# Second-layer output-gate modulation (ada columns 26 and 27) moved from a Vector multiply chain in the expert phase to Tensor-engine row products during attention

A Trainium2 kernel in raw Bass, reviewed for correctness before it was run.

## The reference

~~~python
import jax, jax.numpy as jnp
from jax import lax
import numpy as np
D_MODEL = 1024
BATCH = 1
SEQ = 256
DEPTH = 2
N_A_LAYERS = DEPTH // 2
N_B_LAYERS = DEPTH - N_A_LAYERS
N_DENSE = (DEPTH + 1) // 2
N_MOE = DEPTH // 2
D_RNN = D_MODEL
RNN_BLOCKS = 8
RNN_BLOCK_W = D_RNN // RNN_BLOCKS
CONV_W = 4
LRU_C = 8.0
HEAD_DIM = 64
N_Q_HEADS = D_MODEL // HEAD_DIM
N_KV_HEADS = 4
GROUP = N_Q_HEADS // N_KV_HEADS
WINDOW = 128
BLOCK = 128
ROPE_THETA = 10000.0
D_FF = 3 * D_MODEL
N_EXPERTS = 8
TOP_K = 2
D_FF_EXPERT = 7 * D_MODEL // 2
EPS = 1e-6
F32 = jnp.float32
kernel_name = "hybrid_rglru_yoco_swa_sink_moe"
def rms_norm(x, g):
    x32 = x.astype(F32)
    y = x32 * lax.rsqrt(jnp.mean(x32 * x32, axis=-1, keepdims=True) + EPS)
    return (y * g.astype(F32)).astype(x.dtype)
def modulate(x, g, shift, scale):
    return rms_norm(x, g) * (1 + scale[:, None, :]) + shift[:, None, :]
def rope_tables(positions, dtype):
    inv = ROPE_THETA ** (-jnp.arange(0, HEAD_DIM, 2, dtype=F32) / HEAD_DIM)
    ang = positions.astype(F32)[..., None] * inv
    return jnp.cos(ang)[:, :, None, :].astype(dtype), jnp.sin(ang)[:, :, None, :].astype(dtype)
def rotary(x, cos, sin):
    x1, x2 = jnp.split(x, 2, axis=-1)
    return jnp.concatenate([x1 * cos - x2 * sin, x2 * cos + x1 * sin], axis=-1)
def rglru_mixer(h, w_in, conv_w, conv_b, gx_w, gx_b, ga_w, ga_b, lam, w_out):
    bsz, seq, _ = h.shape
    xb, yb = jnp.split(h @ w_in, 2, axis=-1)
    xp = jnp.pad(xb, ((0, 0), (CONV_W - 1, 0), (0, 0)))
    xc = conv_b + xp[:, 0:seq] * conv_w[0]
    for k in range(1, CONV_W):
        xc = xc + xp[:, k:k + seq] * conv_w[k]
    xblk = xc.reshape(bsz, seq, RNN_BLOCKS, RNN_BLOCK_W)
    r_gate = jax.nn.sigmoid((jnp.einsum('bsnc,ncd->bsnd', xblk, ga_w).reshape(bsz, seq, D_RNN) + ga_b).astype(F32))
    i_gate = jax.nn.sigmoid((jnp.einsum('bsnc,ncd->bsnd', xblk, gx_w).reshape(bsz, seq, D_RNN) + gx_b).astype(F32))
    log_a = -LRU_C * r_gate * jax.nn.softplus(-lam.astype(F32))
    a = jnp.exp(log_a)
    b = jnp.sqrt(-jnp.expm1(2.0 * log_a)) * (i_gate * xc.astype(F32))
    def combine(left, right):
        a1, b1 = left
        a2, b2 = right
        return a1 * a2, a2 * b1 + b2
    _, hs = lax.associative_scan(combine, (a, b), axis=1)
    return (hs.astype(h.dtype) * jax.nn.gelu(yb)) @ w_out
def band_mask(nblk):
    n = jnp.arange(nblk)[:, None, None]
    i = jnp.arange(BLOCK)[None, :, None]
    j = jnp.arange(2 * BLOCK)[None, None, :]
    s = n * BLOCK - BLOCK + j
    d = n * BLOCK + i - s
    return (d >= 0) & (d < WINDOW) & (s >= 0)
def shared_kv(x, c_act, kv_norm, kv_ada_w, kv_ada_b, w_kv, k_norm, cos, sin):
    bsz, seq, _ = x.shape
    shift, scale = jnp.split(c_act @ kv_ada_w + kv_ada_b, 2, axis=-1)
    h = modulate(x, kv_norm, shift, scale)
    k, v = jnp.split(h @ w_kv, 2, axis=-1)
    k = k.reshape(bsz, seq, N_KV_HEADS, HEAD_DIM)
    v = v.reshape(bsz, seq, N_KV_HEADS, HEAD_DIM)
    k = rotary(rms_norm(k, k_norm), cos, sin)
    nblk = seq // BLOCK
    def to_windows(t):
        tb = t.reshape(bsz, nblk, BLOCK, N_KV_HEADS, HEAD_DIM).transpose(1, 0, 2, 3, 4)
        prev = jnp.concatenate([jnp.zeros_like(tb[:1]), tb[:-1]], axis=0)
        return jnp.concatenate([prev, tb], axis=2)
    return to_windows(k), to_windows(v)
def swa_sink_attention(h, w_q, q_norm, sinks, w_o, k_win, v_win, mask, cos, sin):
    bsz, seq, _ = h.shape
    nblk = seq // BLOCK
    q = (h @ w_q).reshape(bsz, seq, N_Q_HEADS, HEAD_DIM)
    q = rotary(rms_norm(q, q_norm), cos, sin)
    qb = q.reshape(bsz, nblk, BLOCK, N_KV_HEADS, GROUP, HEAD_DIM).transpose(1, 0, 2, 3, 4, 5)
    sink = sinks.astype(F32).reshape(N_KV_HEADS, GROUP)
    scale = HEAD_DIM ** -0.5
    def block_attn(args):
        qi, ki, vi, mi = args
        s = jnp.einsum('bqkgd,bskd->bkgqs', qi, ki).astype(F32) * scale
        s = jnp.where(mi[None, None, None], s, -jnp.inf)
        sink_col = jnp.broadcast_to(sink[None, :, :, None, None], s.shape[:-1] + (1,))
        p = jax.nn.softmax(jnp.concatenate([s, sink_col], axis=-1), axis=-1)[..., :-1]
        return jnp.einsum('bkgqs,bskd->bqkgd', p.astype(vi.dtype), vi)
    o = lax.map(block_attn, (qb, k_win, v_win, mask))
    o = o.transpose(1, 0, 2, 3, 4, 5).reshape(bsz, seq, N_Q_HEADS * HEAD_DIM)
    return o @ w_o
def swiglu(h, w_gu, w_down):
    g, u = jnp.split(h @ w_gu, 2, axis=-1)
    return (jax.nn.silu(g) * u) @ w_down
def moe_swiglu(h, w_router, w_gu, w_down):
    bsz, seq, d = h.shape
    t = h.reshape(-1, d)
    logits = (t @ w_router).astype(F32)
    top_v, top_i = lax.top_k(logits, TOP_K)
    top_w = jax.nn.softmax(top_v, axis=-1)
    gates = jnp.sum(jax.nn.one_hot(top_i, N_EXPERTS, dtype=F32) * top_w[..., None], axis=1)
    out = jnp.zeros_like(t)
    for e in range(N_EXPERTS):
        out = out + gates[:, e:e + 1].astype(t.dtype) * swiglu(t, w_gu[e], w_down[e])
    return out.reshape(bsz, seq, d)
def setup_inputs(seed: int = 0) -> dict:
    key = jax.random.key(seed)
    ks = iter(jax.random.split(key, 40))
    nrm = lambda shape, s: jax.random.normal(next(ks), shape, F32) * s
    gain = lambda shape: 1.0 + 0.05 * jax.random.normal(next(ks), shape, F32)
    D = D_MODEL
    x = nrm((BATCH, SEQ, D), 1.0)
    c = nrm((BATCH, D), 1.0)
    offs = jax.random.randint(next(ks), (BATCH, 1), 0, 1024, dtype=jnp.int32)
    positions = (offs + jnp.arange(SEQ, dtype=jnp.int32)[None, :]).astype(jnp.int32)
    ada_w = nrm((DEPTH, D, 6 * D), 0.1 * D ** -0.5)
    ada_b = nrm((DEPTH, 6 * D), 0.02)
    mix_norm = gain((DEPTH, D))
    ffn_norm = gain((DEPTH, D))
    a_w_in = nrm((N_A_LAYERS, D, 2 * D_RNN), D ** -0.5)
    a_conv_w = nrm((N_A_LAYERS, CONV_W, D_RNN), CONV_W ** -0.5)
    a_conv_b = nrm((N_A_LAYERS, D_RNN), 0.02)
    a_gx_w = nrm((N_A_LAYERS, RNN_BLOCKS, RNN_BLOCK_W, RNN_BLOCK_W), RNN_BLOCK_W ** -0.5)
    a_gx_b = nrm((N_A_LAYERS, D_RNN), 0.02)
    a_ga_w = nrm((N_A_LAYERS, RNN_BLOCKS, RNN_BLOCK_W, RNN_BLOCK_W), RNN_BLOCK_W ** -0.5)
    a_ga_b = nrm((N_A_LAYERS, D_RNN), 0.02)
    u = jax.random.uniform(next(ks), (N_A_LAYERS, D_RNN), F32, 0.9, 0.999)
    sig = u ** (1.0 / LRU_C)
    a_lambda = jnp.log(sig) - jnp.log1p(-sig)
    a_w_out = nrm((N_A_LAYERS, D_RNN, D), D_RNN ** -0.5)
    kv_norm = gain((D,))
    kv_ada_w = nrm((D, 2 * D), 0.1 * D ** -0.5)
    kv_ada_b = nrm((2 * D,), 0.02)
    w_kv = nrm((D, 2 * N_KV_HEADS * HEAD_DIM), D ** -0.5)
    k_norm = gain((HEAD_DIM,))
    b_w_q = nrm((N_B_LAYERS, D, N_Q_HEADS * HEAD_DIM), D ** -0.5)
    b_q_norm = gain((N_B_LAYERS, HEAD_DIM))
    b_sinks = nrm((N_B_LAYERS, N_Q_HEADS), 1.0)
    b_w_o = nrm((N_B_LAYERS, N_Q_HEADS * HEAD_DIM, D), (N_Q_HEADS * HEAD_DIM) ** -0.5)
    f_w_gu = nrm((N_DENSE, D, 2 * D_FF), D ** -0.5)
    f_w_down = nrm((N_DENSE, D_FF, D), D_FF ** -0.5)
    m_router = nrm((N_MOE, D, N_EXPERTS), D ** -0.5)
    m_w_gu = nrm((N_MOE, N_EXPERTS, D, 2 * D_FF_EXPERT), D ** -0.5)
    m_w_down = nrm((N_MOE, N_EXPERTS, D_FF_EXPERT, D), D_FF_EXPERT ** -0.5)
    return {"x": x, "c": c, "positions": positions, "ada_w": ada_w, "ada_b": ada_b,
            "mix_norm": mix_norm, "ffn_norm": ffn_norm, "a_w_in": a_w_in, "a_conv_w": a_conv_w,
            "a_conv_b": a_conv_b, "a_gx_w": a_gx_w, "a_gx_b": a_gx_b, "a_ga_w": a_ga_w,
            "a_ga_b": a_ga_b, "a_lambda": a_lambda, "a_w_out": a_w_out, "kv_norm": kv_norm,
            "kv_ada_w": kv_ada_w, "kv_ada_b": kv_ada_b, "w_kv": w_kv, "k_norm": k_norm,
            "b_w_q": b_w_q, "b_q_norm": b_q_norm, "b_sinks": b_sinks, "b_w_o": b_w_o,
            "f_w_gu": f_w_gu, "f_w_down": f_w_down, "m_router": m_router, "m_w_gu": m_w_gu,
            "m_w_down": m_w_down}
def reference(x, c, positions, ada_w, ada_b, mix_norm, ffn_norm, a_w_in, a_conv_w, a_conv_b,
              a_gx_w, a_gx_b, a_ga_w, a_ga_b, a_lambda, a_w_out, kv_norm, kv_ada_w, kv_ada_b,
              w_kv, k_norm, b_w_q, b_q_norm, b_sinks, b_w_o, f_w_gu, f_w_down, m_router,
              m_w_gu, m_w_down):
    cos, sin = rope_tables(positions, x.dtype)
    c_act = jax.nn.silu(c)
    mask = band_mask(x.shape[1] // BLOCK)
    k_win = None
    v_win = None
    for l in range(DEPTH):
        mod = c_act @ ada_w[l] + ada_b[l]
        sh1, sc1, g1, sh2, sc2, g2 = jnp.split(mod, 6, axis=-1)
        if l < N_A_LAYERS:
            h = modulate(x, mix_norm[l], sh1, sc1)
            y = rglru_mixer(h, a_w_in[l], a_conv_w[l], a_conv_b[l], a_gx_w[l], a_gx_b[l],
                            a_ga_w[l], a_ga_b[l], a_lambda[l], a_w_out[l])
        else:
            if l == N_A_LAYERS:
                k_win, v_win = shared_kv(x, c_act, kv_norm, kv_ada_w, kv_ada_b, w_kv, k_norm, cos, sin)
            bi = l - N_A_LAYERS
            h = modulate(x, mix_norm[l], sh1, sc1)
            y = swa_sink_attention(h, b_w_q[bi], b_q_norm[bi], b_sinks[bi], b_w_o[bi],
                                   k_win, v_win, mask, cos, sin)
        x = x + (1 + g1[:, None, :]) * y
        h = modulate(x, ffn_norm[l], sh2, sc2)
        if l % 2 == 0:
            y = swiglu(h, f_w_gu[l // 2], f_w_down[l // 2])
        else:
            y = moe_swiglu(h, m_router[l // 2], m_w_gu[l // 2], m_w_down[l // 2])
        x = x + (1 + g2[:, None, :]) * y
    return x
_drawn_inputs = setup_inputs
def setup_inputs(seed=0):
    import zlib
    import numpy as np
    out = dict(_drawn_inputs(seed))
    spreads = {}
    factors = {'a_gx_b': 4.029, 'a_ga_b': 19.016, 'b_sinks': 21.918, 'k_norm': 3.33, 'b_q_norm': 8.0}
    for name, (base, spread) in spreads.items():
        noise = np.random.default_rng([zlib.crc32(name.encode()), seed]).standard_normal(out[name].shape)
        drawn = base * np.exp(spread * noise) if base else spread * noise
        out[name] = __import__('jax').numpy.asarray(drawn.astype(out[name].dtype))
    for name, factor in factors.items():
        out[name] = (out[name] * factor).astype(out[name].dtype)
    return out
~~~

## The kernel before

This version passed the check below.

Parts that the change does not touch are left out, as marked.

~~~python
import math
from contextlib import ExitStack
import concourse.bass as bass
from concourse import mybir
F32 = mybir.dt.float32
I32 = mybir.dt.int32
F32R = mybir.dt.float32r
BF16 = mybir.dt.bfloat16
ALU = mybir.AluOpType
ACT = mybir.ActivationFunctionType
AX = mybir.AxisListType
P = 128
D = 1024
SEQ = 256
KC = D // P
NB = SEQ // P
D_FF = 3 * D
FE = 7 * D // 2
E = 8
HD = 64
NH = D // HD
NKV = 4
EPS = 1e-6
LRU_C = 8.0
CAP = 96
NBLK = -(-SEQ // CAP)
RING = 7
WB = 4
SLOT = 4096
UC = 512
PAIRS_DENSE = D_FF // (2 * P)
TB = 32
TBLKS = CAP // TB
SW = 1024
SUPERS = -(-FE // SW)
UNITS = 2 * SUPERS + 4 * (SUPERS - 1) + 1
NEG = -1e30
TWO_PI = (6.28125, 0.0019350051879882812, 3.019916050561733e-07)
# ... lines 39 to 44 left out
def build(nc, x, c, positions, inv_freq, ada_w, ada_b, mix_norm, ffn_norm, a_w_in, a_conv_w, a_conv_b,
# ... lines 46 to 48 left out
    with ctx:
        def sb(name, shape, dt=F32):
            return ctx.enter_context(nc.sbuf_tensor(name, shape, dt))
        def sem(name):
            return ctx.enter_context(nc.semaphore(name))
        ring = [sb(f"ring{i}", [P, SLOT]) for i in range(RING)]
        xT = sb("xT", [P, KC, SEQ])
        A = sb("A", [P, KC, SEQ])
# ... lines 57 to 101 left out
        psum = ctx.enter_context(nc.psum_tensor("psum", [P, 8, 512], F32))
        bank = [psum[:, i, :] for i in range(8)]
        with ExitStack() as region:
            def shared(name, shape, dt=F32):
                return region.enter_context(nc.sbuf_tensor(name, shape, dt))
            H = shared("H", [P, KC, SEQ])
            G = shared("G", [P, KC, SEQ])
            B = shared("B", [P, KC, SEQ])
            C = shared("C", [P, KC, SEQ])
            Dd = shared("Dd", [P, KC, SEQ])
            dup = shared("dup", [P, 1024])
            spare = shared("spare", [P, 1024])
            rtmp = shared("rtmp", [P, UC])
            kT = shared("kT", [P, NKV, SEQ])
            vt = shared("vt", [P, NB, NKV * HD])
            sqb = shared("sqb", [P, 2, UC])
            qw = shared("qw", [P, 2, UC])
        with ExitStack() as region:
            dhi = shared("dhi", [P, WB, 1024], F32R)
            fh = shared("fh", [P, KC, SEQ], F32R)
            fl = shared("fl", [P, KC, SEQ], F32R)
            dlo = shared("dlo", [P, WB, 1024], F32R)
            gh = shared("gh", [P, 2, 2, SEQ], F32R)
            gl = shared("gl", [P, 2, 2, SEQ], F32R)
        with ExitStack() as region:
            xe = shared("xe", [P, 2, KC, CAP])
            sg = shared("sg", [P, 3 * SW // 4])
            hs = shared("hs", [P, 3 * SW // 4])
            hT = shared("hT", [P, 2, KC, CAP])
            hT_tail = shared("hT_tail", [P, 4, CAP])
            up_tail = shared("up_tail", [CAP, 256])
            y = shared("y", [P, D])
            xg = shared("xg", [P, D])
            pick = shared("pick", [P, NB, E, CAP])
            late = shared("late", [P, SLOT])
            late_acc = shared("late_acc", [P, 2, UC])
        ada_acc = lambda v: (sqb if v % 4 < 2 else qw)[:, v % 2, :]
        cpad = dup[:, 0:32 * KC].rearrange("p (k m) -> p k m", k=KC)
        iota_i = rtmp[:, 0:NBLK * CAP].bitcast(I32)
        cosq = spare[:, 0:NB * HD].rearrange("p (b d) -> p b d", b=NB)
        sinq = spare[:, NB * HD:2 * NB * HD].rearrange("p (b d) -> p b d", b=NB)
        kdup = dup[:, :].rearrange("p (b h t d) -> p b h t d", b=NB, h=NKV, t=2)
        pa_rows, pb_rows = B[:, 0, 0:P], B[:, 0, P:2 * P]
        flat = lambda t: t[:, :, :].rearrange("p k n -> p (k n)")
        Pb = [part.rearrange("p (b n) -> p b n", b=2) for part in (
            flat(Dd)[:, 0:6 * P], flat(Dd)[:, 6 * P:12 * P], flat(C)[:, 0:6 * P])]
        PT = flat(G)[:, 0:12 * P].rearrange("p (b n) -> p b n", b=4)
        htok = A[:, :, :].rearrange("p k n -> p (k n)").rearrange("p (b n) -> p b n", b=NB)
# ... lines 150 to 156 left out
        h_rows = nc.dram_tensor("h_rows", (SEQ, D), F32)
        gates, pos, msk = rt[:, 9, :, 0:E], rt[:, 10, :, 0:E], rt[:, 11, :, 0:E]
        CA_BIAS, CA_MIX = 0, 112
        CB = P
        CB_FFN, CB_KVN, CB_CONVW, CB_CONVB, CB_GXB, CB_GAB, CB_LAM, CB_C = (
            CB, CB + 16, CB + 24, CB + 56, CB + 64, CB + 72, CB + 80, CB + 88)
        NB_ROWS = 96
# ... lines 164 to 241 left out
        ht_done = sem("ht_done")
        h_stored = sem("h_stored")
        rank_ready = sem("rank_ready")
        pick_ready = sem("pick_ready")
        lists_mm = sem("lists_mm")
        lists_ready = sem("lists_ready")
        xrow_tp = sem("xrow_tp")
        xrow_done = sem("xrow_done")
        out_set = sem("out_set")
        late_in = sem("late_in")
        late_step = sem("late_step")
        late_sum = sem("late_sum")
        g2_bias_in = sem("g2_bias_in")
        g2_mm = sem("g2_mm")
        g2_done = sem("g2_done")
        xg_in = sem("xg_in")
        xe_turned = sem("xe_turned")
        y_moved = sem("y_moved")
        y_ready = sem("y_ready")
        y_plain = sem("y_plain")
        y_added = sem("y_added")
# ... lines 263 to 280 left out
        def moe_part(gu, down, kind, t, h):
            side = lambda s: s[:, :].rearrange("p (k n) -> p k n", k=4)
            if kind == "d":
                src = down[SW * t + 4 * P * h:SW * t + 4 * P * (h + 1), :].rearrange("(i p) n -> p i n", p=P)
                return [(side, src)]
            if t < SUPERS - 1:
                c0 = SW * t + (FE if kind == "u" else 0)
                src = gu.rearrange("(k p) n -> p k n", p=P)[:, 4 * h:4 * h + 4, c0:c0 + SW]
                return [(side, src)]
            rows_of = gu.rearrange("(k p) n -> p k n", p=P)
            return [(lambda s: side(s)[:, :, 0:512], rows_of[:, 4 * h:4 * h + 4, SW * t:FE]),
                    (lambda s: side(s)[:, :, 512:1024], rows_of[:, 4 * h:4 * h + 4, FE + SW * t:2 * FE])]
        def cols_of(w, c0):
            src = w.rearrange("(k p) n -> p k n", p=P)[:, :, c0:c0 + UC]
            return [(lambda s: s[:, 0:KC * UC].rearrange("p (k n) -> p k n", k=KC), src)]
# ... lines 296 to 304 left out
        units, name_of, last_use = [], {}, []
        def unit(name, parts, used_by):
            name_of[name] = len(units)
            units.append(parts)
# ... lines 309 to 311 left out
        ACC_FULL_AT = {T: T // 2 + 1 for T in range(10)}
        ADA_IN_DENSE = 15
        ADA_ROWS = 4
        TURNED = range(10, 26)
# ... lines 316 to 343 left out
        DSTEPS = len(dense_steps)
# ... lines 345 to 363 left out
        ADA_LATE = [v for v in range(10, 10 + ADA_IN_DENSE) if ada_turn_at_step.get(v, DSTEPS) >= DSTEPS]
        def ada_unit(v):
            w, v0 = (ada_w[0], 0) if v < 12 else (kv_ada_w, 12) if v < 16 else (ada_w[1], 16)
            unit(("ada", v), cols_of(w, (v - v0) * UC), ada_used(v))
        def in_unit(i):
            unit(("in", i), cols_of(a_w_in[0], i * UC), (xb_full if i < 2 else yb_full, 2 * (i % 2) + 2))
        def out_unit(i):
            unit(("out", i), cols_of(a_w_out[0], i * UC), (out_full, 2 * i + 2))
        for v in range(4):
            ada_unit(v)
        in_unit(0)
        ada_unit(4)
        in_unit(1)
        unit("gates", [
            (lambda s: s[:, 0:1024].rearrange("p (k n) -> p k n", k=8), a_ga_w[0].rearrange("b c d -> c b d")),
            (lambda s: s[:, 1024:2048].rearrange("p (k n) -> p k n", k=8), a_gx_w[0].rearrange("b c d -> c b d"))],
            (gate_full, KC))
        ada_unit(5)
# ... lines 382 to 389 left out
        for t in range(PAIRS_DENSE):
            unit(("gu", t), gate_up_of(f_w_gu[0], D_FF, t), (dlo_ready, dense_steps.index((t, 3)) + 1))
            if t % 2:
                unit(("down", t // 2), down_of(f_w_down[0], t // 2), (dlo_ready, dense_steps.index((t, 5)) + 1))
            for v in ada_beside(t):
                ada_unit(v)
        unit("kv", cols_of(w_kv, 0), task_end(1))
        ada_unit(25)
        for i in range(2):
            unit(("q", i), cols_of(b_w_q[0], i * UC), task_end(3 + 2 * i))
        for i in range(2):
            unit(("o", i), cols_of(b_w_o[0], i * UC), (o_full, 2 * i + 2))
        U0 = len(units)
        full_at, sofar = [], [0] * RING
        for u in range(U0):
            s = (u - U0) % RING
            sofar[s] += 16 * len(units[u])
            full_at.append((s, sofar[s]))
        for n, (kind, e, t, h) in enumerate(moe_units):
            unit((kind, e, t, h), moe_part(m_w_gu[0][e], m_w_down[0][e], kind, t, h), (unit_used, n + 1))
        for u in range(U0, len(units)):
            s = (u - U0) % RING
# ... lines 412 to 414 left out
        job_at, per_job = [], [0] * RING
        for i, (kind, _, t, h) in enumerate(job_units):
            per_job[i % RING] += 16 * (2 if (kind, t) == ("g", SUPERS - 1) else 1)
            job_at.append(per_job[i % RING])
        acc_tasks = 6
        ACC_FREE_AT = {T: T // 2 + 1 for T in range(6)}
# ... lines 421 to 434 left out
                            j = eng.snap(reg, min_val=E, max_val=E * NBLK)
                            job(j, e, b, **how)
                            eng.reg_add(reg, reg, 1)
        def dense_raw(t, part):
            row = part if part < 4 else 2 * (t % 2) + part - 4
            s = full_at[name_of[("gu", t) if part < 4 else ("down", t // 2)]][0]
            return ring[s][:, 1024 * row:1024 * (row + 1)]
        def moe_raw(n):
            return ring[n % RING][:, :].rearrange("p (k n) -> p k n", k=4)
        gate_banks = psum[:, 0:2, :].rearrange("p b n -> p (b n)")
        up_banks = psum[:, 2:4, :].rearrange("p b n -> p (b n)")
        y_banks = psum[:, 4:6, :].rearrange("p b n -> p (b n)")
        side_bank = lambda T: bank[(0, 1, 6, 7)[T]]
        gate_bank = lambda k: bank[(4, 5)[k % 2]]
        out_half = lambda a: bank[(4, 5, 0, 1)[a // 2]][:, SEQ * (a % 2):SEQ * (a % 2) + SEQ]
        stat_bank = lambda q: bank[6 if q == 1 else 4]
        ada_bank = lambda v: bank[2 + v % 2]
        row_bank = lambda v: bank[6 + v % 2]
        score_bank = lambda j: bank[2 + j]
        rows_bank = lambda i: bank[(6, 7, 0, 1)[i]]
        o_half = lambda a: bank[(0, 1, 7, 2)[a // 2]][:, SEQ * (a % 2):SEQ * (a % 2) + SEQ]
        heads_bank = bank[6]
        turned_bank = bank[7]
        CONSTS = 15
# ... lines 459 to 464 left out
        ROWS_ON_SP = 5
        block = ctx.enter_context(nc.Block())
        @block.sync
        def _(sp):
            sp.dma_start(xin[:, 0:NB, :], x[0].rearrange("(b p) n -> p b n", p=P)).then_inc(x_in, 16)
            for dst, r, src in rows[:ROWS_ON_SP]:
                v = src.rearrange("(r n) -> r n", n=P)
                sp.dma_start(dst[r:r + v.shape[0], :], v).then_inc(par_in, 16)
            for u, parts in enumerate(units):
                s = full_at[u][0]
                if u >= RING:
                    sp.wait_ge(*last_use[u - RING])
                for dst, src in parts:
                    sp.dma_start(dst(ring[s]), src).then_inc(ring_full[s], 16)
                if u == RING - 1:
                    with nc.allow_non_contiguous_dma(reason="256 positions, one per partition"):
# ... lines 481 to 487 left out
            def job(j, e, blk=0):
                gu = m_w_gu[0][bass.ds(e, 1)].rearrange("o r n -> (o r) n")
                down = m_w_down[0][bass.ds(e, 1)].rearrange("o r n -> (o r) n")
                for i, (kind, _, t, h) in enumerate(job_units):
                    sp.wait_ge(unit_used, j * UNITS + (i - RING + 1))
                    for dst, src in moe_part(gu, down, kind, t, h):
                        sp.dma_start(dst(ring[i % RING]), src).then_inc(ring_full[i % RING], 16)
                for n in range(NB):
                    rows_n = out[0][n * P:(n + 1) * P, :]
# ... lines 497 to 558 left out
        def _(act):
# ... lines 560 to 564 left out
            for dst, r, src in rows[ROWS_ON_SP:]:
                v = src.rearrange("(r n) -> r n", n=P)
                act.dma_start(dst[r:r + v.shape[0], :], v).then_inc(par_in, 16)
            act.wait_ge(consts, CONSTS)
            h_sig, sqs, rmss = Signal(h_done), Signal(sq_done), Signal(rms_done)
# ... lines 570 to 615 left out
            def ada_copy(v):
                act.wait_ge(ada_rows, v - 9)
                if v > 10:
                    act.wait_ge(ada_mm, v)
                nc.scalar.activation(sums[:, :], bank[2 + v % 2][:, 0:P], ACT.Copy).then_inc(ada_rowed, 1)
            def first_tap(T):
                act.wait_ge(xb_full, T + 1)
# ... lines 623 to 662 left out
            def dense_hi(n):
                t, part = dense_steps[n]
                if part == 0 or (part == 4 and t % 2 == 0):
                    slot, at = full_at[name_of[("gu", t) if part == 0 else ("down", t // 2)]]
                    act.wait_ge(ring_full[slot], at)
                if n >= WB:
                    act.wait_ge(dense_used, n - WB + 1)
                else:
                    act.wait_ge(mix_done, KC)
                nc.scalar.activation(dhi[:, n % WB, :], dense_raw(t, part), ACT.Copy).then_inc(dhi_ready, 1)
            for n in range(WB):
                dense_hi(n)
            norm(1, [])
            for k in range(KC):
                act.wait_ge(fx_ready, k + 1)
                nc.scalar.activation(fh[:, k, :], A[:, k, :], ACT.Copy).then_inc(fh_ready, 1)
            for n, (t, part) in enumerate(dense_steps):
                if n >= WB:
# ... lines 681 to 690 left out
                if (part == 1 and t) or (m == PAIRS_DENSE - 1 and part == 4):
                    act.wait_ge(hid_done, m + 1)
                    nc.scalar.activation(gh[:, m % 2, :, :], silu[:, :, :], ACT.Copy).then_inc(gh_ready, 1)
            for v in range(10, 10 + ADA_IN_DENSE):
                if v not in ADA_LATE and ada_sum_at_step[v] + WB >= DSTEPS:
# ... lines 696 to 717 left out
            def copy_T(T):
                act.wait_ge(qk_tp, T + 1)
                dst = kT if T < 2 else B
                c0, n = (0, T) if T < 2 else (4 * ((T - 2) // 2), T % 2)
                then(nc.scalar.activation(dst[:, c0:c0 + 4, n * P:(n + 1) * P],
                                          turned_bank[:, :].rearrange("p (a n) -> p a n", a=4), ACT.Copy), qk)
            for T in range(4):
                squares(T)
# ... lines 726 to 743 left out
            def copy_p(p):
                act.wait_ge(pT_mm, p + 1)
                if p >= 2:
                    act.wait_ge(pv_mm, p - 1)
                then(nc.scalar.activation(PT[:, 2 * (p % 2):2 * (p % 2) + 2, :], psum[:, 4:6, 0:3 * P], ACT.Copy), pt)
            exps(0)
            copy_T(4)
            for p in range(NH // 2):
                if p + 1 < NH // 2:
                    exps(p + 1)
                copy_p(p)
                if p == 0:
                    squares(5)
                    roots(5)
                if p == 1:
                    copy_T(5)
            norm(3, [(H, 32, 88)], KC // 2)
            ht = Signal(ht_done)
            for at, i in enumerate((0, 2, 1, 3)):
                act.wait_ge(ht_tp, at + 1)
                if i >= 2:
                    act.wait_ge(h_more, KC // 2)
                then(nc.scalar.activation(htok[:, i // 2, 512 * (i % 2):512 * (i % 2) + 512], rows_bank(i)[:, :],
                                          ACT.Copy), ht)
            act.wait_ge(rt_d, 1)
            then(nc.scalar.activation(rts[:, 4, :], rts[:, 3, :], ACT.Exp), Signal(rt_a))
            act.dma_start(h_rows.ap().rearrange("(b p) n -> p b n", p=P), htok[:, :, :]).then_inc(h_stored, 16)
            def take(b, signal, at):
                act.wait_ge(signal, at)
                for i in range(2):
                    nc.scalar.activation(xe[:, b, 4 * i:4 * i + 4, :],
                                         bank[6 + i][:, 0:4 * CAP].rearrange("p (k s) -> p k s", k=4),
                                         ACT.Copy).then_inc(xe_ready, 1)
            def xrow_out(n):
                act.wait_ge(xrow_tp, n + 1)
                row = (y, xg)[n]
                for i in range(2):
                    ins = nc.scalar.activation(row[:, 512 * i:512 * i + 512], bank[6 + i][:, :], ACT.Copy)
                    ins.then_inc(xrow_done, 1)
                act.wait_ge(xrow_done, 2 * n + 2)
                act.dma_start(out[0][n * P:(n + 1) * P, :], row[:, :]).then_inc(out_set, 16)
            def late_load(i):
                if i:
                    act.wait_ge(late_sum, i)
                (dst, src), = cols_of(ada_w[1], 5 * D + i * UC)
                act.dma_start(dst(late), src).then_inc(late_in, 16)
            def g2_bias():
                act.dma_start(g2row[:, :], ada_b[1][None, 5 * D:6 * D].to_broadcast([P, D])).then_inc(g2_bias_in, 16)
            def silu_of(t, q, g_end):
                act.wait_ge(unit_used, g_end)
                after(act, hs_ready, q)
                if t < SUPERS - 1:
                    nc.scalar.activation(sg[:, :], gate_banks[:, 0:768], ACT.Silu).then_inc(silu_ready, 1)
                else:
                    nc.scalar.activation(sg[0:CAP, 0:512], gate_banks[0:CAP, 0:512], ACT.Silu).then_inc(silu_ready, 1)
                    for b in range(TBLKS):
                        nc.scalar.activation(up_tail[TB * b:TB * b + TB, :], gate_banks[96:128, 256 * b:256 * b + 256],
                                             ACT.Copy).then_inc(up_moved, 1)
            def last_quarter(b, signal):
                return nc.scalar.activation(y[TB * b:TB * b + TB, 768:1024], y_banks[96:128, 256 * b:256 * b + 256],
                                            ACT.Copy).then_inc(signal, 1)
            def y_out(e):
                act.wait_ge(unit_used, used_up_to(moe_units, "d", e, SUPERS - 1))
                if e:
                    act.wait_ge(y_added, 16 * e)
                else:
                    act.wait_ge(out_set, 16 * NB)
                for b in range(TBLKS):
                    last_quarter(b, y_moved)
            take(0, xg_mm, 1)
            late_load(0)
            for n, (kind, e, t, h) in enumerate(moe_units):
                q = SUPERS * e + t
                if h < halves(kind, t) - 1:
                    if kind == "g" and t == 1 and e:
                        y_out(e - 1)
                    continue
                if kind == "g":
                    silu_of(t, q, n + 1)
                elif kind == "u" and e == 0 and 1 <= t <= NB:
                    xrow_out(t - 1)
                    if t == 1:
                        late_load(1)
                    else:
                        g2_bias()
            y_out(E - 1)
            def job(j, e, blk=0):
                take(0, xg_mm, j + (2 - E))
                for n, (kind, _, t, h) in enumerate(job_units):
                    if h < halves(kind, t) - 1:
                        continue
                    if kind == "g":
                        silu_of(t, j * SUPERS + t, j * UNITS + (n + 1))
                act.wait_ge(unit_used, j * UNITS + UNITS)
                nc.scalar.activation(y[0:CAP, 0:768], y_banks[0:CAP, 0:768], ACT.Copy).then_inc(y_plain, 1)
                for b in range(TBLKS):
                    last_quarter(b, y_plain)
                act.wait_ge(selT_mm, j + (1 - E))
                nc.scalar.activation(selT, bank[7][0:CAP, 0:SEQ], ACT.Copy).then_inc(selT_ready, 1)
            act.wait_ge(cnt_ready, 1)
            more_jobs(act, job)
        @block.vector
        def _(dve):
# ... lines 847 to 869 left out
            def ada_chunk(v, k):
                slot, at = full_at[name_of[("ada", v)]]
                w = ring[slot][:, 0:KC * UC].rearrange("p (k n) -> p k n", k=KC)[:, k, :]
                if k == 0:
                    if v >= 4:
                        dve.wait_ge(ada_mm, v - 3)
                    dve.wait_ge(ring_full[slot], at)
                    then(v_.tensor_scalar(ada_acc(v), w, cact[:, 0:1], None, ALU.mult))
                else:
                    then(v_.scalar_tensor_tensor(out=ada_acc(v), in0=w, scalar=cact[:, k:k + 1], in1=ada_acc(v),
                                                 op0=ALU.mult, op1=ALU.add), asum if k == KC - 1 else None)
            def ada(v):
                dve.wait_ge(ada_mm, v + 1)
                total = ada_bank(v)[:, 0:4]
# ... lines 884 to 1022 left out
            for n, (t, part) in enumerate(dense_steps):
# ... lines 1024 to 1033 left out
                if (part == 1 and t) or (m == PAIRS_DENSE - 1 and part == 4):
                    dve.wait_ge(gh_ready, m + 1)
                    v_.tensor_tensor(gl[:, m % 2, :, :], silu[:, :, :], gh[:, m % 2, :, :].bitcast(F32),
                                     ALU.subtract).then_inc(gl_ready, 1)
                for v, at in ada_turn_at_step.items():
                    if at + WB + 1 == n:
                        ada(v)
                for v, k in ada_ops_beside(n):
                    ada_chunk(v, k)
            for v in range(10, 10 + ADA_IN_DENSE):
                if v not in ADA_LATE and ada_turn_at_step[v] + WB + 1 >= DSTEPS:
                    ada(v)
            dve.wait_ge(dense_used, DSTEPS)
            for i in range(4):
# ... lines 1048 to 1054 left out
            then(v_.tensor_scalar(sin2[:, :, 0:32], sin2[:, :, 32:64], -1.0, None, ALU.mult))
            for cos_, sin_, gain in ((cosq, sinq, qg), (cos2, sin2, kg)):
                of = lambda lo: gain[:, None, lo:lo + 32].to_broadcast([P, NB, 32])
                then(v_.tensor_tensor(cos_[:, :, :], cos2[:, :, :], gain[:, None, :].to_broadcast([P, NB, HD]), ALU.mult))
                then(v_.tensor_tensor(sin_[:, :, 0:32], sin2[:, :, 0:32], of(32), ALU.mult))
                then(v_.tensor_tensor(sin_[:, :, 32:64], sin2[:, :, 32:64], of(0), ALU.mult))
            norm(2)
            for v in ADA_LATE:
                ada(v)
            ss, rp = Signal(ss_done), Signal(rope_done)
            def qk(T):
                k_task, n, a = T < 2, T % 2, T
                nh = 4 if k_task else 8
                w = nh * HD
                ps = bank[a % 2][:, 0:w].rearrange("p (h d) -> p h d", d=HD)
                q_ = qw[:, T % 2, 0:w].rearrange("p (h d) -> p h d", d=HD)
                dve.wait_ge(qsq_done, T + 1)
                if k_task:
                    then(v_.tensor_copy(vt[:, n, :], bank[a % 2][:, 256:512]))
# ... lines 1074 to 1095 left out
            for T in range(4):
                qk(T)
                if T == 1:
                    ada(25)
            sce, nms, ess, pns, oe = (Signal(sc_evac), Signal(nm_done), Signal(es_set), Signal(pn_done),
                                      Signal(o_evac))
# ... lines 1102 to 1147 left out
            R = lambda i: rt[:, i, :, 0:E]
# ... lines 1149 to 1220 left out
                dve.wait_ge(hT_ready, q)
                v_.tensor_tensor(hs[0:CAP, 0:256], sg[0:CAP, 0:256], gate_banks[0:CAP, 512:768], ALU.mult)
                dve.wait_ge(up_moved, moved)
                v_.tensor_tensor(hs[0:CAP, 256:512], sg[0:CAP, 256:512], up_tail[:, :], ALU.mult).then_inc(hs_ready, 1)
            def lists_out():
                dve.wait_ge(lists_mm, 1)
                got = bank[7][:, 0:2 * E].rearrange("p (e w) -> p e w", w=2)
                then(v_.tensor_copy(lst_i[:, :], got[0:CAP, :, 0]))
                then(v_.tensor_copy(lst[:, :], got[0:CAP, :, 1]), Signal(lists_ready))
            def late_chunks(i):
                dve.wait_ge(late_in, 16 * i + 16)
                w = late[:, :].rearrange("p (k n) -> p k n", k=KC)
                lt = Signal(late_step)
                lt.n = i * (KC - 1)
                then(v_.tensor_scalar(late_acc[:, i, :], w[:, 0, :], cact[:, 0:1], None, ALU.mult), lt)
                for k in range(1, KC):
                    ins = v_.scalar_tensor_tensor(out=late_acc[:, i, :], in0=w[:, k, :], scalar=cact[:, k:k + 1],
                                                  in1=late_acc[:, i, :], op0=ALU.mult, op1=ALU.add)
                    if k < KC - 1:
                        then(ins, lt)
                ins.then_inc(late_sum, 1)
            def g2_out():
                dve.wait_ge(g2_mm, 1)
                dve.wait_ge(g2_bias_in, 16)
                for i in range(2):
                    half = g2row[:, 512 * i:512 * i + 512]
                    v_.scalar_tensor_tensor(out=half, in0=bank[6 + i][:, :], scalar=1.0, in1=half,
                                            op0=ALU.add, op1=ALU.add).then_inc(g2_done, 1)
            def ranks():
                of = lambda i: rank[:, i, :, :]
                many = rank[:, 2, 0, None, :].to_broadcast([P, NB, E])
                then(v_.scalar_tensor_tensor(out=of(0), in0=pos, scalar=-2.0, in1=many, op0=ALU.mult, op1=ALU.add))
# ... lines 1253 to 1272 left out
            for n, (kind, e, t, h) in enumerate(moe_units):
                if kind == "u" and h == 1:
                    product(SUPERS * e + t, n + 1)
                    turn_hidden(t, SUPERS * e + t)
                elif kind == "g" and (t, h) == (SUPERS - 1, 1):
                    if e + 1 < E:
                        turn_rows(e + 1)
                    product_tail(SUPERS * e + t, TBLKS * (e + 1))
                    turn_tail(SUPERS * e + t)
                elif kind == "u" and (e, t, h) == (0, 1, 0):
                    late_chunks(0)
                elif kind == "d" and (e, t, h) == (0, 0, 0):
                    lists_out()
                    late_chunks(1)
                elif kind == "d" and (e, t, h) == (0, 1, 0):
                    g2_out()
                elif kind == "d" and t == SUPERS - 1:
                    y_scale(e)
            def job(j, e, blk=0):
                select(j + (1 - E), e, blk)
                for b in range(NB):
                    ins = v_.tensor_scalar(selg[:, b, :], iota[:, blk * CAP:(blk + 1) * CAP],
                                           rt[:, 10, b, bass.ds(e, 1)], rt[:, 9, b, bass.ds(e, 1)],
                                           ALU.is_equal, ALU.mult)
                ins.then_inc(selg_ready, 1)
                for n, (kind, _, t, h) in enumerate(job_units):
                    if kind == "u" and h == 1:
                        product(j * SUPERS + t, j * UNITS + (n + 1))
                        turn_hidden(t, j * SUPERS + t)
                    elif kind == "g" and (t, h) == (SUPERS - 1, 1):
                        product_tail(j * SUPERS + t, j * TBLKS + TBLKS)
                        turn_tail(j * SUPERS + t)
# ... lines 1305 to 1313 left out
                dve.wait_ge(orow_out, j * 32 + (32 - 32 * E))
            def then_x(ins, at):
                ins.then_inc(orow_mul, 1)
                dve.wait_ge(orow_mul, at)
            more_jobs(dve, job)
        @block.tensor
        def _(pe):
            mm = nc.tensor.matmul
            def transposed(dst, src, i=ident):
                return nc.tensor.transpose(dst, src, i)
            half_ones = ones[:, :].bitcast(BF16)[:, None, :].to_broadcast([P, 2, 2 * P])
            def keep_clock(b, times):
# ... lines 1326 to 1339 left out
            def arrived(name):
                s, at = full_at[name_of[name]]
                pe.wait_ge(ring_full[s], at)
                return ring[s]
            def columns(name):
                return arrived(name)[:, 0:KC * UC].rearrange("p (k n) -> p k n", k=KC)
            tasks = [0]
            def acc_bank():
                T = tasks[0]
# ... lines 1349 to 1359 left out
            def ada_as_row(v):
# ... lines 1361 to 1364 left out
                last.then_inc(row_mm, 1)
            def ada(v):
                if v >= 2:
                    pe.wait_ge(ada_done, v - 1)
# ... lines 1369 to 1534 left out
            def q_products(T, ks):
                w, n = columns(("q", T // 2 - 1)), T % 2
                for k in ks:
                    last = mm(bank[T % 2][:, :], C[:, k, n * P:(n + 1) * P], w[:, k, :], start=k == 0, stop=k == KC - 1)
# ... lines 1539 to 1566 left out
                g = 2 * p // (NH // NKV)
                v0, v1 = vt[:, 0, g * HD:(g + 1) * HD], vt[:, 1, g * HD:(g + 1) * HD]
                for j in range(2):
                    o = heads_bank[HD * j:HD * j + HD, :]
                    p_ = PT[:, 2 * (p % 2) + j, :]
                    mm(o[:, 0:P], v0, p_[:, 0:P], start=True, stop=True)
                    mm(o[:, P:2 * P], v0, p_[:, P:2 * P], start=True, stop=False)
                    last = mm(o[:, P:2 * P], v1, p_[:, 2 * P:3 * P], start=False, stop=True)
                last.then_inc(pv_mm, 1)
            def o_products(k, blocks):
                pe.wait_ge(o_evac, k + 1)
                for a in blocks:
                    w = columns(("o", a // 4))
                    last = mm(o_half(a), w[:, k, (a % 4) * P:(a % 4 + 1) * P], A[:, k, :],
                              start=k == 0 and a % 2 == 0, stop=k == KC - 1, skip_group_check=True)
                    if k == KC - 1 and a % 2:
                        last.then_inc(o_full, 1)
            for T in range(2, 4):
                acc_bank()
# ... lines 1586 to 1599 left out
            q_products(5, range(4, KC))
            to_T(4)
            wait_free(pe, 4)
            for p in range(NH // 2):
                if p + 2 < NH // 2:
                    scores(p + 2)
                if p:
                    values(p - 1)
                if p == 1:
                    to_T(5)
                if p == 2:
                    wait_free(pe, 5)
                    pe.wait_ge(qkT_done, 6)
                if p < 2:
                    keep_clock(bank[0][:, :], 2)
                probs_T(p)
                if p >= 2:
                    o_products(p - 2, range(6))
            assert tasks[0] == acc_tasks
            values(NH // 2 - 1)
            pe.wait_ge(sc_evac, NH // 2)
            for k in range(6):
                o_products(k, (6, 7))
# ... lines 1623 to 1662 left out
                if n:
                    pe.wait_ge(xrow_done, 2 * n)
                    pe.wait_ge(lists_ready, 1)
                for k in range(KC):
                    last = transposed(bank[6 + k // 4][:, (k % 4) * P:(k % 4 + 1) * P],
                                      xT[:, k, n * P:(n + 1) * P], ident[:, :])
                last.then_inc(xrow_tp, 1)
            def g2_rows():
                pe.wait_ge(xrow_done, 2 * NB)
                pe.wait_ge(late_sum, 2)
                for i in range(2):
                    last = mm(bank[6 + i][:, :], ones[:, :], late_acc[:, i, :], start=True, stop=True)
                last.then_inc(g2_mm, 1)
            def lists():
                pe.wait_ge(pick_ready, NB * E)
                pe.wait_ge(xrow_done, 2)
                for e in range(E):
                    for n in range(NB):
                        last = mm(bank[7][0:CAP, 2 * e:2 * e + 2], pick[:, n, e, :], tg[:, n, e, :],
# ... lines 1682 to 1692 left out
            def in_step(kind, b, h, i, w):
                k = 4 * h + i
                return rounds(gate_banks if kind == "g" else up_banks,
                              lambda j, n: xe[:, b, k, TB * n:TB * n + TB], w[:, i, :], k == 0, k == KC - 1)
            def down_step(t, h, i, w):
                c = 4 * h + i
# ... lines 1699 to 1703 left out
            gather(0)
            for n, (kind, e, t, h) in enumerate(moe_units):
                q = SUPERS * e + t
                w = moe_raw(n)
# ... lines 1708 to 1719 left out
                slot, at = full_at[U0 + n]
                pe.wait_ge(ring_full[slot], at)
                for i in range(4):
                    if kind == "g" and t == 0 and i == 0:
# ... lines 1724 to 1777 left out
NAMES = ["x", "c", "positions", "inv_freq", "ada_w", "ada_b", "mix_norm", "ffn_norm", "a_w_in", "a_conv_w", "a_conv_b",
         "a_gx_w", "a_gx_b", "a_ga_w", "a_ga_b", "a_lambda", "a_w_out", "kv_norm", "kv_ada_w", "kv_ada_b", "w_kv",
         "k_norm", "b_w_q", "b_q_norm", "b_sinks", "b_w_o", "f_w_gu", "f_w_down", "m_router", "m_w_gu", "m_w_down"]
def kernel(**inputs):
# ... lines 1782 to 1787 left out
    for name in NAMES:
        a = np.ascontiguousarray(inv[None, :] if name == "inv_freq" else inputs[name])
        arrays[f"in_{name}"] = a
        args.append(nc.dram_tensor(f"in_{name}", a.shape, mybir.dt.from_np(a.dtype), kind="ExternalInput").ap())
    args.append(nc.dram_tensor("out_0", (1, SEQ, D), F32, kind="ExternalOutput").ap())
# ... lines 1793 to 1796 left out
~~~

## The change

The last two 512-column pieces of `ada_w[1]`, which give the gate `g2`, were loaded into a private 16 KiB buffer and summed by the Vector engine while the experts ran. The change streams them through the weight ring as two ordinary units between the q and o weights. PE multiplies them by a zero-padded copy of `cact` (`cpad_late`) at attention pair 1, in place of one clock-keeping filler. ACT moves the two banks of partial rows to `late_acc`, which `g2_rows` later sums over partitions with `ones`, so Vector loses sixteen long operations and the `late` buffer goes away.

~~~diff
--- before.py
+++ after.py
@@ -123,8 +123,9 @@
             dlo = shared("dlo", [P, WB, 1024], F32R)
             gh = shared("gh", [P, 2, 2, SEQ], F32R)
             gl = shared("gl", [P, 2, 2, SEQ], F32R)
         with ExitStack() as region:
+            late_acc = shared("late_acc", [P, 2, UC])
             xe = shared("xe", [P, 2, KC, CAP])
             sg = shared("sg", [P, 3 * SW // 4])
             hs = shared("hs", [P, 3 * SW // 4])
             hT = shared("hT", [P, 2, KC, CAP])
@@ -132,12 +133,11 @@
             up_tail = shared("up_tail", [CAP, 256])
             y = shared("y", [P, D])
             xg = shared("xg", [P, D])
             pick = shared("pick", [P, NB, E, CAP])
-            late = shared("late", [P, SLOT])
-            late_acc = shared("late_acc", [P, 2, UC])
         ada_acc = lambda v: (sqb if v % 4 < 2 else qw)[:, v % 2, :]
         cpad = dup[:, 0:32 * KC].rearrange("p (k m) -> p k m", k=KC)
+        cpad_late = spare[:, 768:1024].rearrange("p (k m) -> p k m", k=KC)
         iota_i = rtmp[:, 0:NBLK * CAP].bitcast(I32)
         cosq = spare[:, 0:NB * HD].rearrange("p (b d) -> p b d", b=NB)
         sinq = spare[:, NB * HD:2 * NB * HD].rearrange("p (b d) -> p b d", b=NB)
         kdup = dup[:, :].rearrange("p (b h t d) -> p b h t d", b=NB, h=NKV, t=2)
@@ -247,11 +247,11 @@
         lists_ready = sem("lists_ready")
         xrow_tp = sem("xrow_tp")
         xrow_done = sem("xrow_done")
         out_set = sem("out_set")
-        late_in = sem("late_in")
-        late_step = sem("late_step")
-        late_sum = sem("late_sum")
+        cpad_ready = sem("cpad_ready")
+        late_mm = sem("late_mm")
+        late_done = sem("late_done")
         g2_bias_in = sem("g2_bias_in")
         g2_mm = sem("g2_mm")
         g2_done = sem("g2_done")
         xg_in = sem("xg_in")
@@ -396,8 +396,10 @@
         unit("kv", cols_of(w_kv, 0), task_end(1))
         ada_unit(25)
         for i in range(2):
             unit(("q", i), cols_of(b_w_q[0], i * UC), task_end(3 + 2 * i))
+        for v in (27, 26):
+            unit(("ada", v), cols_of(ada_w[1], (v - 16) * UC), (late_mm, 28 - v))
         for i in range(2):
             unit(("o", i), cols_of(b_w_o[0], i * UC), (o_full, 2 * i + 2))
         U0 = len(units)
         full_at, sofar = [], [0] * RING
@@ -440,8 +442,9 @@
             s = full_at[name_of[("gu", t) if part < 4 else ("down", t // 2)]][0]
             return ring[s][:, 1024 * row:1024 * (row + 1)]
         def moe_raw(n):
             return ring[n % RING][:, :].rearrange("p (k n) -> p k n", k=4)
+        late_bank = lambda v: bank[0 if v == 26 else 7]
         gate_banks = psum[:, 0:2, :].rearrange("p b n -> p (b n)")
         up_banks = psum[:, 2:4, :].rearrange("p b n -> p (b n)")
         y_banks = psum[:, 4:6, :].rearrange("p b n -> p (b n)")
         side_bank = lambda T: bank[(0, 1, 6, 7)[T]]
@@ -750,8 +753,12 @@
             copy_T(4)
             for p in range(NH // 2):
                 if p + 1 < NH // 2:
                     exps(p + 1)
+                if p == 1:
+                    for at, v in enumerate((27, 26)):
+                        act.wait_ge(late_mm, at + 1)
+                        nc.scalar.activation(late_acc[:, v - 26, :], late_bank(v)[:, :], ACT.Copy).then_inc(late_done, 1)
                 copy_p(p)
                 if p == 0:
                     squares(5)
                     roots(5)
@@ -781,13 +788,8 @@
                     ins = nc.scalar.activation(row[:, 512 * i:512 * i + 512], bank[6 + i][:, :], ACT.Copy)
                     ins.then_inc(xrow_done, 1)
                 act.wait_ge(xrow_done, 2 * n + 2)
                 act.dma_start(out[0][n * P:(n + 1) * P, :], row[:, :]).then_inc(out_set, 16)
-            def late_load(i):
-                if i:
-                    act.wait_ge(late_sum, i)
-                (dst, src), = cols_of(ada_w[1], 5 * D + i * UC)
-                act.dma_start(dst(late), src).then_inc(late_in, 16)
             def g2_bias():
                 act.dma_start(g2row[:, :], ada_b[1][None, 5 * D:6 * D].to_broadcast([P, D])).then_inc(g2_bias_in, 16)
             def silu_of(t, q, g_end):
                 act.wait_ge(unit_used, g_end)
@@ -810,9 +812,8 @@
                     act.wait_ge(out_set, 16 * NB)
                 for b in range(TBLKS):
                     last_quarter(b, y_moved)
             take(0, xg_mm, 1)
-            late_load(0)
             for n, (kind, e, t, h) in enumerate(moe_units):
                 q = SUPERS * e + t
                 if h < halves(kind, t) - 1:
                     if kind == "g" and t == 1 and e:
@@ -821,11 +822,9 @@
                 if kind == "g":
                     silu_of(t, q, n + 1)
                 elif kind == "u" and e == 0 and 1 <= t <= NB:
                     xrow_out(t - 1)
-                    if t == 1:
-                        late_load(1)
-                    else:
+                    if t == NB:
                         g2_bias()
             y_out(E - 1)
             def job(j, e, blk=0):
                 take(0, xg_mm, j + (2 - E))
@@ -1060,8 +1059,10 @@
                 then(v_.tensor_tensor(sin_[:, :, 32:64], sin2[:, :, 32:64], of(0), ALU.mult))
             norm(2)
             for v in ADA_LATE:
                 ada(v)
+            then(v_.memset(cpad_late[:, :, :], 0.0))
+            then(v_.tensor_copy(cpad_late[:, :, 0], cact[:, :]), Signal(cpad_ready))
             ss, rp = Signal(ss_done), Signal(rope_done)
             def qk(T):
                 k_task, n, a = T < 2, T % 2, T
                 nh = 4 if k_task else 8
@@ -1226,20 +1227,8 @@
                 dve.wait_ge(lists_mm, 1)
                 got = bank[7][:, 0:2 * E].rearrange("p (e w) -> p e w", w=2)
                 then(v_.tensor_copy(lst_i[:, :], got[0:CAP, :, 0]))
                 then(v_.tensor_copy(lst[:, :], got[0:CAP, :, 1]), Signal(lists_ready))
-            def late_chunks(i):
-                dve.wait_ge(late_in, 16 * i + 16)
-                w = late[:, :].rearrange("p (k n) -> p k n", k=KC)
-                lt = Signal(late_step)
-                lt.n = i * (KC - 1)
-                then(v_.tensor_scalar(late_acc[:, i, :], w[:, 0, :], cact[:, 0:1], None, ALU.mult), lt)
-                for k in range(1, KC):
-                    ins = v_.scalar_tensor_tensor(out=late_acc[:, i, :], in0=w[:, k, :], scalar=cact[:, k:k + 1],
-                                                  in1=late_acc[:, i, :], op0=ALU.mult, op1=ALU.add)
-                    if k < KC - 1:
-                        then(ins, lt)
-                ins.then_inc(late_sum, 1)
             def g2_out():
                 dve.wait_ge(g2_mm, 1)
                 dve.wait_ge(g2_bias_in, 16)
                 for i in range(2):
@@ -1278,13 +1267,10 @@
                     if e + 1 < E:
                         turn_rows(e + 1)
                     product_tail(SUPERS * e + t, TBLKS * (e + 1))
                     turn_tail(SUPERS * e + t)
-                elif kind == "u" and (e, t, h) == (0, 1, 0):
-                    late_chunks(0)
                 elif kind == "d" and (e, t, h) == (0, 0, 0):
                     lists_out()
-                    late_chunks(1)
                 elif kind == "d" and (e, t, h) == (0, 1, 0):
                     g2_out()
                 elif kind == "d" and t == SUPERS - 1:
                     y_scale(e)
@@ -1572,8 +1558,14 @@
                     mm(o[:, 0:P], v0, p_[:, 0:P], start=True, stop=True)
                     mm(o[:, P:2 * P], v0, p_[:, P:2 * P], start=True, stop=False)
                     last = mm(o[:, P:2 * P], v1, p_[:, 2 * P:3 * P], start=False, stop=True)
                 last.then_inc(pv_mm, 1)
+            def late_rows(v):
+                w = columns(("ada", v))
+                for k in range(KC):
+                    j = 32 * (k % 4)
+                    last = mm(late_bank(v)[j:j + 32, :], cpad_late[:, k, :], w[:, k, :], start=k < 4, stop=k >= 4)
+                last.then_inc(late_mm, 1)
             def o_products(k, blocks):
                 pe.wait_ge(o_evac, k + 1)
                 for a in blocks:
                     w = columns(("o", a // 4))
@@ -1605,13 +1597,18 @@
                     scores(p + 2)
                 if p:
                     values(p - 1)
                 if p == 1:
+                    pe.wait_ge(cpad_ready, 1)
+                    late_rows(27)
+                    late_rows(26)
+                    pe.wait_ge(late_done, 1)
                     to_T(5)
                 if p == 2:
                     wait_free(pe, 5)
                     pe.wait_ge(qkT_done, 6)
-                if p < 2:
+                    pe.wait_ge(late_done, 2)
+                if p < 1:
                     keep_clock(bank[0][:, :], 2)
                 probs_T(p)
                 if p >= 2:
                     o_products(p - 2, range(6))
@@ -1668,9 +1665,8 @@
                                       xT[:, k, n * P:(n + 1) * P], ident[:, :])
                 last.then_inc(xrow_tp, 1)
             def g2_rows():
                 pe.wait_ge(xrow_done, 2 * NB)
-                pe.wait_ge(late_sum, 2)
                 for i in range(2):
                     last = mm(bank[6 + i][:, :], ones[:, :], late_acc[:, i, :], start=True, stop=True)
                 last.then_inc(g2_mm, 1)
             def lists():
~~~

## The check

The check is the build for the chip, then a run in the instruction-level simulator with its race detector on. The run must end, and the outputs must be finite and agree with the reference within bounds. The ways it can end:

A. it passes
B. a data race: two accesses to the same memory (SBUF, PSUM or DRAM) that nothing orders, a PSUM bank conflict among them
C. a semaphore race: a wait that different increments can meet, or an increment or clear that is not ordered with a wait and can change what the wait sees
D. deadlock or hang: instructions wait on each other for ever, whether the build finds the cycle, the simulator stops, or the run times out
E. NaN or inf turns up in an output or on the way
F. wrong values: finite, but they differ from the reference by more than the check allows
G. a read of memory that was never written or still holds another tile's data, or an access out of bounds
H. the build refuses the kernel: no space, an operand or instruction that the hardware rules do not allow, or a check of the builder such as low-precision accumulation
I. the chip stops the program with an error

## The review, before the run

**Arithmetic of the rows.** `late_rows` puts chunk k in quadrant `32 * (k % 4)`. It starts at k<4 and accumulates at k>=4. Each quadrant is its own zero region, as the Trainium skill's PSUM page says, so the four open groups do not clear each other. Column 0 of `cpad_late` holds `cact` and the rest is zero, so 124 rows are zero and four hold partial sums. `ones` then adds them to the full product. Safe.

**`cpad_late`.** It is `spare[:, 768:1024]`, clear of `cosq` and `sinq` (0:256). It overlays the end of `dlo`, but the memset follows `dve.wait_ge(dense_used, DSTEPS)`. PE waits on `cpad_ready`. Safe as far as the shown uses of `spare` go.

**Ring.** The order is kv, ada25, q0, q1, ada27, ada26, o0, o1, then MoE. MoE units 3 and 4 reuse the ada slots and wait for `late_mm` 1 and 2. PE produces these in the same order, 27 then 26. Safe.

**Banks.**
- Bank 7 last held `to_T(4)`. ACT runs `copy_T(4)` before `copy_p(0)`, and `values(0)`, which consumes that copy's PT, precedes `late_rows(27)` on PE. `to_T(5)` then waits for `late_done` 1.
- Bank 0 is freed by `wait_free(pe, 4)`. `o_products(0, ...)` follows `late_done` 2, and the p=1 `keep_clock` on bank 0 is gone.

**Deadlock.** At p=1 ACT needs `late_mm`. PE reaches it with only `cpad_ready`, the ring and work that ACT and Vector have already issued. PE's wait on `late_done` is met before ACT's `copy_p(1)`. There is no cycle.

**Lifetime of `late_acc`: the least trusted place.** The three `ExitStack` regions reuse one SBUF range. `late_acc` is now the first tensor of the third region, so it occupies bytes 0 to 4095 from the base (2 × 512 × 4). The first tensor of the first region is `H`, bytes 0 to 8191, so `late_acc` lies on `H[:, 0:4, :]`.

ACT fills `late_acc` inside the attention loop at p=1. After that loop ACT runs `norm(3, [(H, 32, 88)], KC // 2)`. Column 88 is 4 × 22, the start of layer 1's `sh2`, so this tuple names the destination of the modulated FFN input. `act.wait_ge(h_more, KC // 2)` before the later `htok` writes shows the other half of the chunks being made elsewhere. All of `H` is therefore rewritten, and the low four chunks replace both halves of `late_acc`.

`g2_rows` runs much later, after `xrow_done` reaches `2 * NB`, and multiplies `ones` by those bytes. It then reads normalised activations of 256 tokens in chunks 0 to 3. Each output column is a sum of 128 values of order one, about ±11, where g2 should be a few hundredths. `g2_out` adds the bias and 1, and this scales the expert output everywhere. The result is finite and far outside any bound.

In the old version the position was harmless: `late_acc` lay at about byte 51712 (over `kT` and `vt`) and was written only in the expert phase. Moving the write earlier stretched its life across `norm(3)`.

A race report is unlikely. The copy, the `H` writes and the PE read are ordered by the `late_done`, `H` and `xrow_done` waits. The detector sees a clean sequence of overwrites.

**Other shifted tensors.** `xe` now covers `H[:, 4:8]` and the start of `G`; `pick` lies within `Dd`. Both are written after the attention buffers and router reads are finished. Region size shrinks, so space is not an issue.

Chances: A 5%, B 4%, C 1%, D 2%, E 1%, F 82%, G 3%, H 1%, I 1%.

Forecast: F

## The result

The version read memory that it had not written, or went out of bounds.

~~~text
RuntimeError: Attempt to read data for sbuf tensor late_acc (id: 77) accessed memory that's potentially conflicting with
  - H (line 106, 
~~~

## The repair

A later version passed the same check. Against the failing version:

~~~diff
--- before.py
+++ after.py
@@ -118,28 +118,29 @@
             qw = shared("qw", [P, 2, UC])
         with ExitStack() as region:
             dhi = shared("dhi", [P, WB, 1024], F32R)
             fh = shared("fh", [P, KC, SEQ], F32R)
             fl = shared("fl", [P, KC, SEQ], F32R)
             dlo = shared("dlo", [P, WB, 1024], F32R)
             gh = shared("gh", [P, 2, 2, SEQ], F32R)
             gl = shared("gl", [P, 2, 2, SEQ], F32R)
         with ExitStack() as region:
-            late_acc = shared("late_acc", [P, 2, UC])
             xe = shared("xe", [P, 2, KC, CAP])
             sg = shared("sg", [P, 3 * SW // 4])
             hs = shared("hs", [P, 3 * SW // 4])
             hT = shared("hT", [P, 2, KC, CAP])
             hT_tail = shared("hT_tail", [P, 4, CAP])
             up_tail = shared("up_tail", [CAP, 256])
             y = shared("y", [P, D])
             xg = shared("xg", [P, D])
             pick = shared("pick", [P, NB, E, CAP])
+            unshared = shared("unshared", [P, 1408])
+            late_acc = shared("late_acc", [P, 2, UC])
         ada_acc = lambda v: (sqb if v % 4 < 2 else qw)[:, v % 2, :]
         cpad = dup[:, 0:32 * KC].rearrange("p (k m) -> p k m", k=KC)
         cpad_late = spare[:, 768:1024].rearrange("p (k m) -> p k m", k=KC)
         iota_i = rtmp[:, 0:NBLK * CAP].bitcast(I32)
         cosq = spare[:, 0:NB * HD].rearrange("p (b d) -> p b d", b=NB)
         sinq = spare[:, NB * HD:2 * NB * HD].rearrange("p (b d) -> p b d", b=NB)
         kdup = dup[:, :].rearrange("p (b h t d) -> p b h t d", b=NB, h=NKV, t=2)
         pa_rows, pb_rows = B[:, 0, 0:P], B[:, 0, P:2 * P]
         flat = lambda t: t[:, :, :].rearrange("p k n -> p (k n)")
~~~

## Which parts matter

Each of these was run through the same check:

- only the part of the repair at lines 137 to 137 (from `ada_acc = lambda v: (sqb if v % 4 < 2 else qw)[:, v % 2, :]`) of the failing version: was refused by the build ("ValueError: Tensor name 'late_acc' already used (TensorDebugInfo(tensor_name='late_acc', format='NHC', shape=VecI64([128, 2, 512]))) /   line 1791, in kernel: build(nc, *args) /   line 138, in build: late_acc = shared("late_acc", [P, 2, UC])")

## Why

**The fault.** The three `with ExitStack() as region:` blocks lay their tensors over one SBUF range. In bytes per partition from the start of that range, the failing version places:

- first region: `H` 0–8191, then `G`, `B`, `C`, and `Dd` up to 40959, then `dup` 40960–45055;
- third region: `late_acc = shared("late_acc", [P, 2, UC])` comes first. It takes 2 × 512 × 4 = 4096 bytes, at 0–4095.

So `late_acc` lies on `H[:, 0:4, :]`, since each chunk of `H` is 1024 bytes.

The change also moved the write of `late_acc` to an earlier time. Before, Vector wrote it during the expert phase. Now ACT writes it inside the attention loop at `if p == 1:`, with `nc.scalar.activation(late_acc[:, v - 26, :], late_bank(v)[:, :], ACT.Copy)`.

**Order of events.**
1. ACT copies the two banks into `late_acc` during attention.
2. After that loop ACT calls `norm(3, [(H, 32, 88)], KC // 2)`, which makes the FFN input of the second layer in `H`. Its body is left out, but the tuple names `H`. The wait `act.wait_ge(h_more, KC // 2)` that follows points to the other chunks being made on another engine.
3. In the expert phase PE reaches `g2_rows`, where `mm(bank[6 + i][:, :], ones[:, :], late_acc[:, i, :], ...)` reads `late_acc`.

By then the bytes hold `H`. The simulator stops on a read of `late_acc` and names `H`, which agrees with this order. The `line 106` in the message is the `return region.enter_context(...)` line inside `shared`, through which every tensor of the three regions is made. The tensor name in the message, not the line, is what identifies the overlap.

**The repair.** It moves `late_acc` to the end of the third region, behind a spacer. The tensors from `xe` to `pick` end at 35328. `unshared` adds 1408 × 4 = 5632 bytes, so `late_acc` starts at 40960 and ends at 45055. That is exactly the range of `dup` and clear of `H`. From the printed code, `dup` serves as `cpad` and `kdup`; the passing run agrees that it is free by then.

The spacer matters by the same arithmetic. Without it `late_acc` would start at 35328, inside `Dd`. `Pb` uses `flat(Dd)[:, 0:12 * P]`, bytes 32768–38911, for the attention blocks. `late_acc` would then be written over them while later pairs still run (not run). Nothing printed accesses `unshared`; it only shifts the address.

This is a cure and not a silencing. The bytes no longer lie under `H`, and the later version also passes the comparison with the reference. The new ring units, `cpad_late`, the banks 0 and 7, and the `late_mm` and `late_done` waits are the same in the passing version, so they were not at fault.

**What the part run shows.** Adding the new lines while keeping the old allocation is refused, because the name `late_acc` is used twice. That shows only that the old line must go. It does not test the move without the spacer.

**What stays open.** The message is cut after `H (line 106, `, so other tensors may be listed. It names neither the reading nor the overwriting instruction. `g2_rows` is the only reader of `late_acc` printed, and the writes in `norm(3)` are inferred from its arguments.

## On a chip

Nothing shown suggests that a chip would object to the read. By the code's order, PE would multiply `ones` by normalised activations in place of the partial rows, so `g2` and the expert output it scales would be wrong. This rests on the kernel's layout and order of operations; no chip run is shown.

## The review in hindsight

The review found the cause: `late_acc` at bytes 0–4095 on `H`, written at p=1, overwritten by `norm(3, [(H, 32, 88)], KC // 2)` and read later by `g2_rows`. The deciding step was to set the byte offsets of the first and third regions side by side and then to follow the life of `late_acc` across `norm(3)`.

It chose F instead of G. The step that went wrong is "The result is finite and far outside any bound." It let the run continue past the read to the final comparison. What the review says about ordering is not contradicted: the run ended at the read, not in a race report.

The three regions hold separately named tensors over the same addresses, and its own account has `late_acc` read while its bytes hold `H`'s data. That is a read of memory holding another tensor's data, which comes before any output is compared. The wrong value of "about ±11" was never reached in this run.

## What to carry to other kernels

When a write moves to an earlier phase, compute the byte range of its buffer and list every tensor that shares those bytes, then check that none is written between the new write and the last read, and that none still holds data that is read after the new write. In overlaid regions, allocation order decides what lies underneath, so putting a tensor first or last can change which live buffer it shares. Good ordering between engines does not help here: a properly ordered overwrite by another tensor still makes a later read such as the matmul in `g2_rows` illegal, and this simulator stops at that read before any values are compared.
